# A change to a kernel

A Trainium2 kernel in raw Bass. Each change is traced through the code before it is run; then its result is given, and at the end why.

## The inputs

From the reference program:

~~~python
D_MODEL = 1024
BATCH = 1
SEQ = 512
DEPTH = 2
SSM_WIDTH = D_MODEL // 2
SSM_GROUP = 16
SSM_GROUPS = SSM_WIDTH // SSM_GROUP
SSM_STATE = 64
POOL_WIDTH = D_MODEL // 2
POOL_WINDOWS = (2, 4, 8, 16)
POOL_GROUP = POOL_WIDTH // len(POOL_WINDOWS)
HEAD_DIM = 64
N_HEADS = (D_MODEL // 2) // HEAD_DIM
N_KV_HEADS = 2
GQA_GROUP = N_HEADS // N_KV_HEADS
ATTN_WIDTH = N_HEADS * HEAD_DIM
KV_WIDTH = N_KV_HEADS * HEAD_DIM
BRANCH_WIDTH = D_MODEL // 2
N_BRANCH = 3
CMP_BLOCK = 32
CMP_STRIDE = 16
CMP_HIDDEN = 256
SEL_BLOCK = 64
SEL_TOP = 16
WINDOW = 512
Q_BLOCK = 64
ROPE_THETA = 10000.0
FF_HIDDEN = -(-8 * D_MODEL // (3 * 256)) * 256
DEEPNORM_ALPHA = (2 * DEPTH) ** 0.25
DEEPNORM_BETA = (8 * DEPTH) ** -0.25
LN_EPS = 1e-5
NEG = -1e30
IN_SIZES = (SSM_WIDTH, POOL_WIDTH, ATTN_WIDTH) + (KV_WIDTH,) * 6 + (3 * N_HEADS, N_BRANCH * D_MODEL)
IN_WIDTH = sum(IN_SIZES)
IN_OFFSETS = tuple(sum(IN_SIZES[:i + 1]) for i in range(len(IN_SIZES) - 1))
~~~

The reference program's inputs, by name, type and shape:

~~~text
x: float32 [1, 512, 1024]
positions: int32 [1, 512]
w_in: float32 [2, 1024, 5400]
ssm_a_re: float32 [2, 32, 64]
ssm_a_im: float32 [2, 32, 64]
ssm_log_dt: float32 [2, 32]
ssm_b_re: float32 [2, 32, 64, 16]
ssm_b_im: float32 [2, 32, 64, 16]
ssm_c_re: float32 [2, 32, 16, 64]
ssm_c_im: float32 [2, 32, 16, 64]
ssm_d: float32 [2, 512]
ssm_w_glu: float32 [2, 512, 1024]
pool_w: float32 [2, 4, 128, 128]
pool_scale: float32 [2, 512]
cmp_pos: float32 [2, 2, 32, 64]
cmp_w1: float32 [2, 2, 2048, 256]
cmp_b1: float32 [2, 2, 256]
cmp_w2: float32 [2, 2, 256, 64]
w_branch: float32 [2, 3, 512, 1024]
w_out: float32 [2, 1024, 1024]
ln_g: float32 [2, 2, 1024]
ln_b: float32 [2, 2, 1024]
ffn_w_in: float32 [2, 1024, 5632]
ffn_w_out: float32 [2, 2816, 1024]
~~~

## The kernel

This version passes the check below. Parts that the changes do not touch are left out, as marked.

~~~python
import math
from contextlib import ExitStack
import numpy as np
import concourse.bass as bass
from concourse import mybir
D, S, L, P = 1024, 512, 2, 128
KD = D // P
FF = 2816
KF = FF // P
HD, CH, NCMP, CSTR = 64, 256, 31, 16
NP = 32
SG, SC, SN = 32, 16, 64
# ... lines 13 to 24 left out
NQ = (KF - 2) // 2
NV = 7 * NQ
# ... lines 27 to 35 left out
OF = OO + NO
OG = OF + NF
NSLAB = OG + NG
NST = NSLAB - NV + 4 * NQ
QUADS = OF + 4
# ... lines 41 to 43 left out
FF_OUTS = NQ + 2
# ... lines 45 to 58 left out
def build_program(nc, wstream, w1s, smalls, norms, normrows, consts, xin, xtok, pos, out):
# ... lines 60 to 64 left out
    ADD, SUB, MUL, MAX, MIN = ALU.add, ALU.subtract, ALU.mult, ALU.max, ALU.min
# ... lines 66 to 70 left out
    def place(name, at, shape, dt=f32):
# ... lines 72 to 89 left out
    raw = own("raw", [P, 2, 1024])
# ... lines 91 to 131 left out
    at = big_at + 8192 + 10 * S
# ... lines 133 to 144 left out
    at = big_at + 17408
# ... lines 146 to 153 left out
    at = big_at + 4096
# ... lines 155 to 159 left out
    at = xf_at
# ... lines 161 to 165 left out
    at = big_at + 8192
# ... lines 167 to 179 left out
    at = ys_at
# ... lines 181 to 190 left out
    at = big_at + 12288
# ... lines 192 to 233 left out
    a11 = place("a11", big_at + 15360, [P, 1024])
    a21 = place("a21", ys_at + 2048, [P, 1024])
# ... lines 236 to 241 left out
    with ctx:
        ps = ctx.enter_context(nc.psum_tensor("ps", [P, 8, S], f32))
        def sem(name):
            return ctx.enter_context(nc.semaphore(name))
        raw_loaded = [sem("raw_loaded_even"), sem("raw_loaded_odd")]
        hi_ready, lo_ready, slab_done = sem("hi_ready"), sem("lo_ready"), sem("slab_done")
        act_out_freed, dve_out_freed = sem("act_out_freed"), sem("dve_out_freed")
        x_in = [sem("x_in_%d" % g) for g in range(4)]
        x_hi, x_ready = sem("x_hi"), sem("x_ready")
        consts_in, small_head_in, small_in = sem("consts_in"), sem("small_head_in"), sem("small_in")
        w1_in = [sem("w1_keys_in"), sem("w1_values_in")]
        rope_arg, rope_done = sem("rope_arg"), sem("rope_done")
        toep_zero = sem("toep_zero")
        qgate_psum, qgate_copied, qgate_tok, qgate_tanh = (sem(n) for n in ("qgate_psum", "qgate_copied", "qgate_tok", "qgate_tanh"))
        k_shifted, krot_done = [sem("k_rope_shifted"), sem("k_cmp_shifted")], sem("krot_done")
        vtok_psum, vtok_ready = sem("vtok_psum"), sem("vtok_ready")
        z_perm, z_ready = sem("z_perm"), sem("z_ready")
        z2_in = [sem("z2_keys_in"), sem("z2_values_in")]
        hid_tok, hid_copied, hid_psum, hid_biased, hid_ready = (
            sem(n) for n in ("hid_tok", "hid_copied", "hid_psum", "hid_biased", "hid_ready"))
        kc_psum, kc_ready = sem("kc_psum"), sem("kc_ready")
        masks_ready = sem("masks_ready")
        gelu_arg, gelu_tanh = sem("gelu_arg"), sem("gelu_tanh")
        dt_ready, angle_ready, sincos_ready = (sem(n) for n in ("dt_ready", "angle_ready", "sincos_ready"))
        lam_ready, eph_ready = (sem(n) for n in ("lam_ready", "eph_ready"))
        u_stored, u8_in = sem("u_stored"), [sem("u8_in_%d" % j) for j in range(4)]
        mats_even_ready, vt_psum, vt_ready, ka_psum, ka_copied, k_stored, k_zeroed = (
            sem(n) for n in ("mats_even_ready", "vt_psum", "vt_ready", "ka_psum", "ka_copied", "k_stored", "k_zeroed"))
        mats_ready = [mats_even_ready, sem("mats_odd_ready")]
        vmat_ready = sem("vmat_ready")
        toep_in = [sem("toep_in_even"), sem("toep_in_odd")]
        x_state_psum, x_state_taken, h_ready, y_psum, y8_ready, yt_psum, yfm_in = (sem(n) for n in ("x_state_psum", "x_state_taken", "h_ready", "y_psum", "y8_ready", "yt_psum", "yfm_in"))
        ygelu_ready, ys_hi, ys_ready = sem("ygelu_ready"), sem("ys_hi"), sem("ys_ready")
        qrot_psum, q_shifted, q_ready = sem("qrot_psum"), sem("q_shifted"), sem("q_ready")
        keys_split, keys_moved = sem("keys_split"), sem("keys_moved")
        cs_psum, cs_taken, cs_shift, cs_exp, cs_ready, cs_tpsum, cs_tready = (
            sem(n) for n in ("cs_psum", "cs_taken", "cs_shift", "cs_exp", "cs_ready", "cs_tpsum", "cs_tready"))
        s_psum, s_max, s_exp, s_ratio, p_first, p_second, s_tpsum, pt_first, pt_second, o_psum, o_hi, o_ready = (
            sem(n) for n in ("s_psum", "s_max", "s_exp", "s_ratio", "p_first", "p_second", "s_tpsum", "pt_first", "pt_second", "o_psum", "o_hi", "o_ready"))
        pool_ready, mix_psum, mix_hi_ready, mix_ready = sem("pool_ready"), sem("mix_psum"), sem("mix_hi_ready"), sem("mix_ready")
        glu_tanh, glu_raw, glu_hi, glu_ready = sem("glu_tanh"), sem("glu_raw"), sem("glu_hi"), sem("glu_ready")
        mg_tanh, mg_raw, mg_hi, mg_ready = sem("mg_tanh"), sem("mg_raw"), sem("mg_hi"), sem("mg_ready")
        t_psum, ln_var, ln_sd, ln_scalars, ln_first, ln_second, xt_psum, ln_x = (
# ... lines 285 to 291 stand in the diff
        rows_in, dressed, seeded = sem("rows_in"), sem("dressed"), sem("seeded")
        out_done = sem("out_done")
        block = ctx.enter_context(nc.Block())
        def tile_bank(fh, t):
            return 4 + t if fh == 0 else t
        def turned_bank(half, g):
            return (4, 5, 0, 1)[g] if half == 0 else (6, 7, 2, 3)[g]
        def f_bank(c):
            return (4, 5, 2, 3)[c]
        def quad_banks(q):
            return (6, 7, 4, 5) if q % 2 == 0 else (0, 1, 2, 3)
        def a22(q):
            return a_x[q % 2][:, :]
        def a12(q):
            return a_x[1 - q % 2][:, :]
        def quad_weights(q, v):
            return (a11[:, :], raw[:, 1, :], raw[:, 0, :], a12(q), a21[:, :], raw[:, 1, :], a22(q))[v]
        def quad_hi(w):
            return (wq_h[:, :], whi[:, 0, :], whi[:, 1, :])[w % 3]
        def quad_lo(w):
            return (wq_l[:, :], wlo[:, 0, :], wlo[:, 1, :])[w % 3]
        def quad_slab(l, q, v):
            return l * NSLAB + QUADS + 7 * q + v
        def first_half(buf, q):
            return buf[:, 2 * q + 2:2 * q + 4, 0:256]
        def second_half(buf, q):
            return buf[:, 2 * q + 2:2 * q + 4, 256:512]
        def two(x):
            return x.rearrange("p (f n) -> p f n", f=2)
        def token_view(buf, half, g):
            return buf[:, 2 * half:2 * half + 2, 2 * P * g:2 * P * g + 2 * P].rearrange("p t (m j) -> p m t j", j=P)
        def block_view(buf, half, g):
            return buf[:, 2 * g:2 * g + 2, 2 * P * half:2 * P * half + 2 * P].rearrange("p m (t j) -> p m t j", j=P)
        def b1_bank(i):
            return (0, 4, 0, 2, 4, 0, 2, 4, 0, 2, 0)[i]
        def unit_part(j, u):
            if j == 3 or u < 2:
                return u // 2, 4 * (u % 2), 4 * (u % 2) + 4
            return ((1, 0, 3), (1, 3, 6), (1, 6, 8), (2, 0, 2), (2, 2, 5), (2, 5, 8))[u - 2]
        def sbank(i):
            return 4 if i % 2 == 0 else 0
        def turned_at(i, kv):
            n = P * (i % 8 // 2 + 1)
            return (2, n * kv) if n <= S // 2 else (2 + kv, 0)
        def mix_bank(g):
            return (4, 5, 6, 4)[g]
        def first_slab(j):
            return OAT + 3 * j
        def att_bufs(j):
            return qraws[j % 2], qsh_b if j else qsh_a, pc_b if j else pc_a
        def smv(name, *shape):
            a, b = SM[name]
            v = sm[:, a:b]
            if len(shape) == 2:
                v = v.rearrange("p (a b) -> p a b", a=shape[0])
            return v
        def cnv(name):
            a, b = CN[name]
            return cn[:, a:b]
        def par_c(name, j):
            return smv(name, GP, SC)[:, 4 * j:4 * j + 4, :]
        def over(tab, q, n, j):
            return tab[:, q, 0:n, 4 * j:4 * j + 4].rearrange("p t g -> p g t").unsqueeze(3).to_broadcast([P, 4, n, SC])
        def taps(x, n):
            return x.unsqueeze(2).to_broadcast([P, 4, n, SC])
        v4 = "p (g t c) -> p g t c"
        def bc(ap, axis, n):
            v = ap.unsqueeze(axis)
            shape = list(v.shape)
            shape[axis] = n
            return v.to_broadcast(shape)
        @block.sync
        def _(sp):
            sp.dma_start(raw[:, 0, :], wstream[0, :, :]).then_inc(raw_loaded[0], 16)
            sp.wait_ge(x_hi, 2)
            sp.dma_start(raw[:, 1, :], wstream[1, :, :]).then_inc(raw_loaded[1], 16)
            def load_slab(n, s, skipped):
# ... lines 369 to 382 stand in the diff
                sp.dma_start(a21[:, :], wstream[at + 2, :, :]).then_inc(a21_in, 16)
                if q:
                    sp.wait_ge(lo_ready, quad_slab(l, q - 1, 6) + 3)
                else:
                    sp.wait_ge(t_sum, l * 4 + 4)
                sp.dma_start(a12(q), wstream[at + 1, :, :]).then_inc(a12_in, 16)
            def load_w1(l, m):
                j, part = m // 4, slice(1024 * (m % 4), 1024 * (m % 4) + 1024)
                sp.dma_start(w1[:, j, part], w1s[l * 2 + j, :, part]).then_inc(w1_in[j], 16)
            for l in range(L):
                for c in range(8):
                    load_slab(l * NSLAB + c, c % 2, l * (NSLAB - NST))
                    if c == 2 and l:
                        sp.wait_ge(ln_x, l * 16)
                    if c in (2, 3) and l:
                        for t in (2 * c - 4, 2 * c - 3):
                            sp.dma_start(scr_x[:, t, :], xt[:, t, :]).then_inc(x_stored, 16)
                    if c == 3:
                        sp.wait_ge(slab_done, l * NSLAB + 4)
                    if c in (3, 4, 5, 6):
                        load_w1(l, 2 * c - 6)
                        load_w1(l, 2 * c - 5)
                with sp.Fori(0, (OF + 2 - 8) // 2) as h:
                    for s in range(2):
                        load_slab(l * NSLAB + 8 + h * 2 + s, s, l * (NSLAB - NST))
# ... lines 408 to 414 stand in the diff
                with sp.Fori(0, NG // 2 - (l == L - 1)) as h:
                    for s in range(2):
                        load_slab(l * NSLAB + OG + h * 2 + s, s, (l + 1) * (NSLAB - NST))
            for g in range(4):
                if g % 2 == 0:
                    sp.wait_ge(ln_x, (2 * L - 1) * 8 + g // 2 + 1)
                else:
                    sp.wait_ge(x_ready, 2 * L * 8 + g // 2 + 1)
                cols = slice(2 * P * g, 2 * P * g + 2 * P)
                sp.dma_start(out[:, 0:2, cols], xt[:, 0:2, cols]).then_inc(out_done, 16)
            for t in (2, 3):
                sp.wait_ge(ln_x, (2 * L - 1) * 8 + t + 1)
                sp.dma_start(out[:, t, 0:S], xt[:, t, 0:S]).then_inc(out_done, 16)
                sp.wait_ge(x_ready, 2 * L * 8 + t + 1)
                sp.dma_start(out[:, t, S:], xt[:, t, S:]).then_inc(out_done, 16)
            sp.wait_ge(out_done, 128)
        @block.gpsimd
        def _(pool):
            def wait(signal, value):
                pool.drain()
                pool.wait_ge(signal, value)
                pool.tensor_tensor(carry[:, 0:1], carry[:, 1:2], carry[:, 1:2], ADD)
            head = 3 * GP
            def load_head(l):
                pool.dma_start(sm[:, 0:head], smalls[l, :, 0:head]).then_inc(small_head_in, 16)
            def load_small(l):
                pool.dma_start(sm[:, head:NSM], smalls[l, :, head:NSM]).then_inc(small_in, 16)
            load_head(0)
            pool.memset(toep[:, :, :], 0.0).then_inc(toep_zero, 1)
            pool.memset(carry[:, :], 0.0).then_inc(toep_zero, 1)
            pool.wait_ge(toep_zero, 2)
            wait(x_in[3], 16)
            pool.dma_start(cn[:, :], consts).then_inc(consts_in, 16)
            pool.dma_start(kro[:, 0, :].bitcast(i32), pos.partition_broadcast(P)).then_inc(consts_in, 16)
            pool.dma_start(nrm[:, :, :], norms).then_inc(consts_in, 16)
            load_small(0)
            for j in range(4):
                pool.dma_start(scr_k[j, :, :, 0:P], toep[0:SC, :, :]).then_inc(k_zeroed, 16)
            def tt(o, a, b, op):
                return pool.tensor_tensor(o, a, b, op)
            def cmul(orr, oi, ar, ai, br, bi, t1, t2):
# ... lines 456 to 458 left out
                tt(orr, t1, t2, SUB)
# ... lines 460 to 464 left out
            for l in range(L):
                if l:
                    wait(mix_ready, l * 4 + 1)
                    load_head(l)
                    load_small(l)
                wait(sincos_ready, l + 1)
# ... lines 471 to 475 left out
                    lo, n = slice(1, w + 1), slice(w + 1, 2 * w + 1)
                    pr, pi = bc(php[:, 0, w, :], 1, w), bc(php[:, 1, w, :], 1, w)
                    cmul(php[:, 0, n, :], php[:, 1, n, :], php[:, 0, lo, :], php[:, 1, lo, :], pr, pi, lam[:, 0, lo, :], lam[:, 1, lo, :])
                    pool.drain()
                tt(lam[:, 0, :, :], php[:, 0, :, :], rp[:, :, :], MUL)
                tt(lam[:, 1, :, :], php[:, 1, :, :], rp[:, :, :], MUL).then_inc(lam_ready, 1)
                pool.tensor_copy(eph[:, :, :, 1], php[:, :, 8, :])
                pool.drain()
                w = 1
                while 2 * w < NCH:
                    cmul(st[:, 12, :], st[:, 13, :], eph[:, 0, :, w], eph[:, 1, :, w], eph[:, 0, :, w], eph[:, 1, :, w], st[:, 14, :], st[:, 15, :])
                    pool.drain()
                    w *= 2
                    old, new = slice(0, w), slice(w, 2 * w)
                    cmul(eph[:, 0, :, new], eph[:, 1, :, new], eph[:, 0, :, old], eph[:, 1, :, old],
                         bc(st[:, 12, :], 2, w), bc(st[:, 13, :], 2, w), r8m[:, :, 0:w], r8m[:, :, w:2 * w])
                    pool.drain()
                pool.tensor_copy(r8m[:, :, :], bc(rp[:, 8, :], 2, NCH))
                pool.drain()
                pool.memset(r8m[:, :, 0:1], 0.0).then_inc(eph_ready, 1)
                wait(krot_done, l * 3 + 3)
                pool.wait_ge(kc_psum, l + 1)
                pool.wait_ge(mats_ready[0], l * 2 + 1)
                pool.wait_ge(toep_in[0], l * 32 + 16)
                for rows in (slice(0, HD), slice(HD, P)):
                    pool.dma_start(kro_b[rows, :, :], kro[HD:P, :, :]).then_inc(keys_moved, 16)
                wait(keys_moved, l * 48 + 32)
                pool.dma_start(kro[HD:P, :, :], kro[0:HD, :, :]).then_inc(keys_moved, 16)
                def shift_q(j):
                    slab = first_slab(j - 1)
                    wait(act_out_freed, l * ACT_OUTS + 2 + (slab + 1))
                    q, q_shift, _ = att_bufs(j)
                    for a in range(0, P, HD):
                        h = HD // 2
                        pool.dma_start(q_shift[a:a + h, :], q[a + h:a + HD, :]).then_inc(q_shifted, 16)
                        pool.dma_start(q_shift[a + h:a + HD, :], q[a:a + h, :]).then_inc(q_shifted, 16)
                shift_q(1)
                shift_q(2)
                shift_q(3)
                for t in range(4):
                    wait(slab_done, l * NSLAB + OC + 15 + t // 2 + 3)
                    pool.dma_start(xt[:, t, :], (scr_x if l else xtok)[:, t, :]).then_inc(x_back, 16)
# ... lines 518 to 523 stand in the diff
                for i, (blk, k) in enumerate(blocks):
                    wh = whi[:, slot, blk * P:blk * P + P]
                    wl = wlo[:, slot, blk * P:blk * P + P]
                    pe.matmul(ps[:, bank, :], wh, hi[:, k, :], start=first and i == 0, stop=False)
                    pe.matmul(ps[:, bank, :], wh, lo[:, k, :], start=False, stop=False)
                    m = pe.matmul(ps[:, bank, :], wl, hi[:, k, :], start=False, stop=last and i == len(blocks) - 1)
                return m
            def x_slab(h, c, bank, freed, o):
                pe.wait_ge(lo_ready, h * 2 + (c + 3))
                pe.wait_ge(freed, o)
                products(bank, c % 2, [(k, k) for k in range(KD)], xh, xl).then_inc(slab_done, 1)
            def x_quarter(n, half, g, x_before):
                cols = slice(2 * P * half, 2 * P * half + 2 * P)
                dst = ps[:, 4 + n % 2, cols]
                pe.wait_ge(x_ready, x_before + 4 * half + g + 1)
                for k in (2 * g, 2 * g + 1):
                    opens = k == 0 and half == 0
                    if x_before:
                        wh, wl = whi_end[:, 1 + n % 2, k * P:k * P + P], wlo_end[:, 1 + n % 2, k * P:k * P + P]
                    else:
                        wh, wl = whi[:, n % 2, k * P:k * P + P], wlo[:, n % 2, k * P:k * P + P]
                    pe.matmul(dst, wh, xh[:, k, cols], start=opens, stop=False, skip_group_check=half == 1)
                    pe.matmul(dst, wh, xl[:, k, cols], start=False, stop=False, skip_group_check=half == 1)
                    m = pe.matmul(dst, wl, xh[:, k, cols], start=False, stop=k == KD - 1, skip_group_check=half == 1)
                return m
            def residual(n, fh):
                if n != 2:
                    pe.wait_ge(seeded, (8 * n if n < 2 else 16) + 4 * fh + 4)
                    return
                if fh == 0:
                    pe.wait_ge(x_back, (n // 2 + 1) * 64)
                for t in range(4):
                    for m in range(4):
                        pe.matmul(ps[:, tile_bank(fh, t), P * m:P * m + P], xt[:, t, P * (4 * fh + m):P * (4 * fh + m) + P], ident,
                                  start=m == 0, stop=False, is_transpose=True)
            def token_products(seed, high, low, fh, t, k0, hi, lo, last, parts=(0, 1)):
                dst = ps[:, tile_bank(fh, t), :]
                for q in parts:
                    a, b = hi[:, k0 + q, P * t:P * t + P], lo[:, k0 + q, P * t:P * t + P]
                    wh, wl = high[:, S * q:S * q + S], low[:, S * q:S * q + S]
                    pe.matmul(dst, a, wh, start=False, stop=False, skip_group_check=seed)
                    pe.matmul(dst, a, wl, start=False, stop=False, skip_group_check=seed)
# ... lines 566 to 585 left out
            def to_tokens(n, at, pairs, hi, lo, freed, taken, each, rt):
                for fh in range(2):
# ... lines 588 to 590 left out
                    for s in range(pairs - 3 * fh):
                        c = at + fh * pairs + s
                        pe.wait_ge(lo_ready, c + 3)
# ... lines 594 to 601 left out
                for s in range(3):
                    pe.wait_ge(lo_ready, b - 2 + s + 3)
# ... lines 604 to 617 left out
            def first_slabs():
                pe.wait_ge(lo_ready, 3)
                for g in range(4):
                    x_quarter(0, 0, g, 0)
                pe.wait_ge(lo_ready, 4)
# ... lines 623 to 628 left out
            def first_pair(n, at, rt):
                pe.wait_ge(lo_ready, at + 3)
                for g in range(4):
                    x_quarter(at, 0, g, n * 8)
                pe.wait_ge(lo_ready, at + 4)
# ... lines 634 to 644 left out
            for l in range(L):
# ... lines 646 to 844 left out
                def part_slab(n, k0, k1):
                    if k0 == 0:
                        pe.wait_ge(lo_ready, l * NSLAB + (n + 3))
# ... lines 848 to 870 left out
                for i in range(32):
# ... lines 872 to 891 left out
                    elif j == 3:
# ... lines 893 to 905 left out
                with pe.Fori(0, NGL // 2) as i:
# ... lines 907 to 909 left out
                    for c in range(2):
                        pe.wait_ge(lo_ready, h * 2 + (c + 3))
# ... lines 912 to 916 left out
                for c in range(2 * NC):
# ... lines 918 to 923 left out
                    pe.wait_ge(lo_ready, l * NSLAB + OC + c + 3)
# ... lines 925 to 937 left out
                def quad_product(q, v, bank, hi, lo, opens=False):
                    w = 7 * q + v
                    pe.wait_ge(lo_ready, quad_slab(l, q, v) + 3)
# ... lines 941 to 954 left out
                for q in range(NQ):
                    a, e, c, b = quad_banks(q)
                    done = l * NQ + q
                    pe.wait_ge(ff_out, l * FF_OUTS + q + 1)
                    quad_product(q, 0, a, *x_block(0, 0), opens=True)
                    pe.wait_ge(t_ready, l * 4 + 1)
                    quad_product(q, 1, e, *t_block(0), opens=True)
                    pe.wait_ge(t_ready, l * 4 + 2)
                    pe.wait_ge(quad_act, 5 * done + 1)
                    quad_product(q, 2, c, *t_block(1))
                    quad_product(q, 3, a, *x_block(1, 0))
                    pe.wait_ge(t_ready, l * 4 + 3)
                    pe.wait_ge(quad_act, 5 * done + 3)
                    quad_product(q, 4, c, *t_block(2))
                    quad_product(q, 5, b, *x_block(1, 1))
                    pe.wait_ge(t_ready, l * 4 + 4)
                    pe.wait_ge(quad_added, 2 * done + 1)
# ... lines 972 to 975 left out
        def _(act):
# ... lines 977 to 979 left out
            def split_hi(h, c):
                act.wait_ge(raw_loaded[c % 2], loads(h + (c // 2 + 1)))
                act.wait_ge(slab_done, h * 2 + (c + 1))
                act.activation(whi[:, c % 2, :], raw[:, c % 2, :], ACT.Copy).then_inc(hi_ready, 1)
            def split_end_hi(c, slot, free):
                act.wait_ge(raw_loaded[c % 2], loads(c // 2 + 1))
                act.wait_ge(slab_done, free + 3)
                act.activation(whi_end[:, slot, :], raw[:, c % 2, :], ACT.Copy).then_inc(hi_ready, 1)
            def split_next_hi(c, free):
                act.wait_ge(raw_loaded[c % 2], loads(c // 2 + 1))
                act.wait_ge(slab_done, free + 3)
                act.activation(whi[:, c % 2, :], raw[:, c % 2, :], ACT.Copy).then_inc(hi_ready, 1)
# ... lines 992 to 1070 left out
            for l in range(L):
# ... lines 1072 to 1202 left out
                def b1_out(i):
# ... lines 1204 to 1206 left out
                    elif i < 8 and i % 2 == 0:
# ... lines 1208 to 1331 left out
                        act.activation(gt[:, :], ps[:, 2 * c + 1, :], ACT.Tanh, scale=0.5).then_inc(glu_tanh, 1)
                        act.wait_ge(glu_raw, l * 4 + i * 2 + (c + 1))
                        act.activation(glh[:, ds(i * 2 + c, 1), :].rearrange("p a n -> p (a n)"), gv[:, :], ACT.Copy, scale=0.5).then_inc(glu_hi, 1)
                def merged_hi(pr):
                    act.wait_ge(mg_raw, l * 4 + pr + 1)
                    act.activation(mgh[:, 2 * pr:2 * pr + 2, :], acc[:, :, :], ACT.Copy, scale=0.5 / ALPHA).then_inc(mg_hi, 1)
                for c in range(2 * NC):
                    split_hi(hl_ + OC // 2, c + 1)
                    if c % 5 == 3:
                        slab_out(hl_ + OC // 2, c)
                        act.activation(tg2[:, :, :].rearrange("p b n -> p (b n)"), ps[:, 0:2, :].rearrange("p b n -> p (b n)"), ACT.Tanh, scale=0.5)\
                           .then_inc(mg_tanh, 1)
                    if c % 5 == 0 and c:
                        merged_hi(c // 5 - 1)
                    if l == 0 and c == 2 * NC - 2:
                        act.wait_ge(x_back, 64)
                        seeds(0, (0, 1))
                    if l == 0 and c == 2 * NC - 1:
                        seeds(0, (2, 3))
                for c in range(1, NO - 1):
                    split_hi(0, l * NSLAB + OO + c)
                    if c == 1:
                        merged_hi(3)
                    if c == 2 and l == 0:
                        act.wait_ge(dve_out_freed, l * DVE_OUTS + 4 + DF)
                        seeds(1)
                stage_splits(l * NSLAB + OO, KD // 2, False)
                ln_part(l * 2, l * NSLAB + OF, xt)
                def pair_tanh(i, buf):
                    act.wait_ge(slab_done, l * NSLAB + OF + 2 * i + 3)
                    act.activation(buf[:, :], ps[:, f_bank(2 * i), :], ACT.Tanh, scale=0.5).then_inc(ff_tanh, 1)
                def token_hi(i):
                    act.wait_ge(t_sum, l * 4 + i + 1)
                    act.activation(tok_h[i][:, :, :], tok_f[i][:, :, :], ACT.Copy).then_inc(t_hi, 1)
                def quad_split_hi(q, v):
                    if v > 6:
                        q, v = q + 1, v - 7
                    done, n = l * NQ + q, quad_slab(l, q, v)
                    if q == NQ:
                        act.wait_ge(raw_loaded[v], loads(n // 2 + 1))
                        act.wait_ge(slab_done, n)
                        act.activation(whi[:, v, :], raw[:, v, :], ACT.Copy).then_inc(hi_ready, 1)
# ... lines 1374 to 1381 stand in the diff
                    act.wait_ge(ff_out, l * FF_OUTS + (s + 2 if s < 4 else FF_OUTS))
                    if s < 4:
                        act.wait_ge(slab_done, quad_slab(l, NQ - 1, 1 + s // 2) + 3)
                    act.activation(hh[:, 2 * s:2 * s + 2, :], hid_f[:, 2 * s:2 * s + 2, :], ACT.Copy, scale=0.5 / ALPHA).then_inc(hs_hi, 1)
                for i in range(2):
                    token_hi(i)
                act.wait_ge(t_sum, l * 4 + 4)
                quad_split_hi(0, 0)
                pair_tanh(0, ft)
                quad_split_hi(0, 1)
                for i in range(2, 4):
                    token_hi(i)
                for q in range(NQ):
                    last = q == NQ - 1
                    a, e, c, b = quad_banks(q)
                    done, outs = l * NQ + q, l * FF_OUTS + q + 2
                    quad_split_hi(q, 2)
                    if q == 0:
                        pair_tanh(1, p5)
                    act.wait_ge(slab_done, quad_slab(l, q, 0) + 3)
                    act.activation(ps[:, c, :], ps[:, a, :], ACT.Copy).then_inc(quad_act, 1)
                    quad_split_hi(q, 3)
                    if q:
                        act.wait_ge(gated_second, done)
                    else:
                        act.wait_ge(ff_out, outs)
                    act.wait_ge(slab_done, quad_slab(l, q, 1) + 3)
                    act.activation(p5[:, :], ps[:, e, :], ACT.Copy).then_inc(quad_act, 1)
                    quad_split_hi(q, 4)
                    if last:
                        act.wait_ge(ff_out, outs)
                        act.wait_ge(dressed, l * KD + 4)
                        seeds(0, (0,))
                    act.wait_ge(slab_done, quad_slab(l, q, 2) + 3)
                    act.activation(ps[:, b, :], ps[:, c, :], ACT.Copy).then_inc(quad_act, 1)
                    quad_split_hi(q, 5)
                    if last:
                        seeds(0, (1, 2))
                    quad_split_hi(q, 6)
                    act.wait_ge(ff_out, outs)
                    act.wait_ge(slab_done, quad_slab(l, q, 3) + 3)
                    act.activation(ft[:, :], ps[:, a, :], ACT.Tanh, scale=0.5).then_inc(quad_act, 1)
# ... lines 1424 to 1431 left out
                    act.wait_ge(quad_added, 2 * done + 2)
# ... lines 1433 to 1445 left out
        def _(dve):
            def split_lo(h, c):
                dve.wait_ge(hi_ready, h * 2 + (c + 1))
                dve.tensor_tensor(wlo[:, c % 2, :], raw[:, c % 2, :], whi[:, c % 2, :].bitcast(f32), SUB).then_inc(lo_ready, 1)
            def split_end_lo(c, slot):
                dve.wait_ge(hi_ready, c + 1)
                dve.tensor_tensor(wlo_end[:, slot, :], raw[:, c % 2, :], whi_end[:, slot, :].bitcast(f32), SUB).then_inc(lo_ready, 1)
            def slab_out(h, c):
                dve.wait_ge(slab_done, h * 2 + (c + 3))
            def tt(o, a, b, op):
                return dve.tensor_tensor(o, a, b, op)
            def cmul(orr, oi, ar, ai, br, bi, t1, t2, conj=False, neg_i=False):
# ... lines 1458 to 1460 left out
                tt(orr, t1, t2, ADD if conj else SUB)
# ... lines 1462 to 1465 left out
                if neg_i:
                    return dve.scalar_tensor_tensor(oi, t1, -1.0, t2, MUL, SUB)
                return tt(oi, t1, t2, SUB if conj else ADD)
            def cmul4(orr, oi, ar, ai, br, bi, t, conj=False, taken=None):
# ... lines 1470 to 1476 left out
                tt(orr, t[0], t[1], ADD if conj else SUB)
                return tt(oi, t[2], t[3], SUB if conj else ADD)
            def turns(x, k):
                dve.tensor_scalar(k, x, 1.0 / (2 * math.pi), MAGIC, MUL, ADD)
                dve.drain()
                dve.tensor_scalar(k, k, MAGIC, None, SUB)
# ... lines 1483 to 1493 left out
            def first_stats(done):
                dve.wait_ge(slab_done, done)
                for t in range(4):
                    dve.bn_stats(lnst[:, t, 0, :], ps[:, tile_bank(0, t), :])
            def second_stats(n, t, done):
                if t < 3:
                    dve.wait_ge(t_psum, n * 3 + t + 1)
                else:
                    dve.wait_ge(slab_done, done)
# ... lines 1503 to 1515 left out
            def last_scalars(t):
# ... lines 1517 to 1523 left out
                dve.tensor_scalar(xt[:, t, 0:S], ps[:, tile_bank(0, t), :], lnmv[:, t, 0:1], lnrs[:, t:t + 1], SUB, MUL).then_inc(ln_first, 1)
# ... lines 1525 to 1532 left out
            def halves(n, half, g, rt, last):
# ... lines 1534 to 1546 left out
                tt(block_view(xl, half, g), x, hi.bitcast(f32), SUB).then_inc(x_ready, 1)
            def ln_part(n, next_slab, rt):
                def first_columns(half):
                    for t in (2 * half, 2 * half + 1):
                        x = dve.tensor_scalar(rt[:, t, 0:S], ps[:, tile_bank(0, t), :], lnmv[:, t, 0:1], lnrs[:, t:t + 1], SUB, MUL)
# ... lines 1552 to 1580 left out
            dve.memset(tiny[:, 0:1], 0.0).then_inc(lo_ready, 2)
# ... lines 1582 to 1603 left out
            for q in range(4):
# ... lines 1605 to 1608 left out
                tt(xl[:, v[0], v[1]].rearrange(four, j=P), x, xh[:, v[0], v[1]].rearrange(four, j=P).bitcast(f32), SUB).then_inc(x_ready, 2)
# ... lines 1610 to 1612 left out
            for l in range(L):
# ... lines 1614 to 1655 left out
                def coefficients():
                    dve.wait_ge(lam_ready, l + 1)
                    dve.tensor_scalar(st[:, 5, :], lam[:, 0, 1, :], 1.0, None, SUB)
# ... lines 1659 to 1721 left out
                def key_parts():
# ... lines 1723 to 1728 left out
                    for v in range(2):
                        x = tt(k_low[v][:, :, :], whole[v][:, :, :], k_high[v][:, :, :].bitcast(f32), SUB)
# ... lines 1731 to 1809 left out
                def query_low(j):
                    q = att_bufs(j)[0]
                    dve.drain()
                    for v in range(2):
                        rows, other = slice(HD * v, HD * v + HD), slice(HD - HD * v, P - HD * v)
                        x = tt(q_parts[j][v][other, :], q[rows, :], q_parts[j][v][rows, :].bitcast(f32), SUB)
# ... lines 1816 to 1825 left out
                def compressed_shift(j):
# ... lines 1827 to 1830 left out
                    tt(pc[:, :, :, :], pc[:, :, :, :], per_column(mc), SUB).then_inc(cs_shift, 1)
# ... lines 1832 to 1858 left out
                def heads_low(j):
                    dve.wait_ge(o_hi, l * 4 + (j + 1))
                    tt(nsl[:, j, :], ps[:, 7, :], nsh[:, j, :].bitcast(f32), SUB).then_inc(o_ready, 1)
# ... lines 1862 to 1872 left out
                def gelu_low(j):
                    dve.wait_ge(ys_hi, l * 4 + (j + 1))
                    dve.scalar_tensor_tensor(ysl[:, j, :].rearrange("p (n t) -> p n t", t=TAP), ygt[:, :].rearrange("p (t n) -> p n t", n=NCH), 0.5,
                                             ysh[:, j, :].rearrange("p (n t) -> p n t", t=TAP).bitcast(f32), MUL, SUB).then_inc(ys_ready, 1)
# ... lines 1877 to 1893 left out
                def pool_means(g):
# ... lines 1895 to 1898 left out
                    dve.scalar_tensor_tensor(pla[:, g, w:S], v[:, w:S], 1.0 / w, upool[:, g, w:S], MUL, SUB)
                    dve.drain()
                    return tt(pla[:, g, 0:w], v[:, 0:w], upool[:, g, 0:w], SUB)
                def mix_low(g):
                    dve.wait_ge(mix_hi_ready, l * 4 + (g + 1))
                    dve.scalar_tensor_tensor(pll[:, g, :], ps[:, mix_bank(g), :], smv("psc")[:, g:g + 1], plh[:, g, :].bitcast(f32), MUL, SUB)\
# ... lines 1905 to 1955 left out
                with dve.Fori(0, NGL // 2) as i:
                    h = hl_ + OGL // 2 + i
                    for c in range(2):
# ... lines 1959 to 1963 left out
                        dve.scalar_tensor_tensor(gll[:, o, :].rearrange("p a n -> p (a n)"), gv[:, :], 0.5,
                                                 glh[:, o, :].rearrange("p a n -> p (a n)").bitcast(f32), MUL, SUB).then_inc(glu_ready, 1)
                        dve.drain()
                        dve.memset(tiny[:, 0:1], 0.0).then_inc(dve_out_freed, 2)
                def low_parts(pr):
                    dve.wait_ge(mg_hi, l * 4 + pr + 1)
                    dve.scalar_tensor_tensor(mgl[:, 2 * pr:2 * pr + 2, :], acc[:, :, :], 0.5 / ALPHA, mgh[:, 2 * pr:2 * pr + 2, :].bitcast(f32), MUL, SUB)\
# ... lines 1971 to 2005 left out
                            low_parts(3)
                    split_end_lo(b, 0)
                    if not last:
                        split_end_lo(b + 1, 1)
                stage(l * NSLAB + OO, KD // 2, True)
                ln_part(l * 2, l * NSLAB + OF, xt)
                def dress(i, step):
                    cols = slice(i * P, i * P + P)
                    if step == 0:
                        tt(xt[:, :, cols], xt[:, :, cols], bc(gain_rows[:, cols], 1, 4), MUL)
                    else:
                        dve.drain()
                        tt(xt[:, :, cols], xt[:, :, cols], bc(shift_rows[:, cols], 1, 4), ADD).then_inc(dressed, 1)
                def x_quadrant(kb, half):
                    return xg[:, 2 * half:2 * half + 2, S * kb:S * kb + S].rearrange("p t (m j) -> p m t j", j=P)
                def t_view(i):
                    return tok_f[i][:, :, :].rearrange("p m (t j) -> p m t j", j=P)
                def token_lo(i):
                    dve.wait_ge(t_hi, l * 4 + i + 1)
                    tt(tok_l[i][:, :, :], tok_f[i][:, :, :], tok_h[i][:, :, :].bitcast(f32), SUB).then_inc(t_ready, 1)
                def pair_out(i, buf):
                    dve.wait_ge(ff_tanh, l * 2 + i + 1)
                    dve.scalar_tensor_tensor(buf[:, :], buf[:, :], 1.0, ps[:, f_bank(2 * i), :], ADD, MUL)
                    dve.drain()
                    dve.wait_ge(slab_done, l * NSLAB + OF + 2 * i + 4)
                    tt(hid_f[:, i, :], buf[:, :], ps[:, f_bank(2 * i + 1), :], MUL).then_inc(ff_out, 1)
                def quad_split_lo(q, v):
                    if v > 6:
                        q, v = q + 1, v - 7
                    dve.wait_ge(hi_ready, quad_slab(l, q, v) + 1)
                    if q == NQ:
                        tt(wlo[:, v, :], raw[:, v, :], whi[:, v, :].bitcast(f32), SUB).then_inc(lo_ready, 1)
                        return
                    w = 7 * q + v
                    tt(quad_lo(w), quad_weights(q, v), quad_hi(w).bitcast(f32), SUB).then_inc(lo_ready, 1)
                def sum_1(q):
                    dve.drain()
                    dve.wait_ge(a22_in, 16 * (l * NQ + q + 1))
                    dve.wait_ge(a21_in, 16 * (l * NQ + q + 1))
                    tt(raw[:, 1, :], a21[:, :], a22(q), ADD).then_inc(w_sums, 1)
                def sum_2(q):
# ... lines 2047 to 2059 stand in the diff
                    dve.wait_ge(slab_done, quad_slab(l, q, 4) + 3)
                    tt(second_half(hid_f, q), two(p5[:, :]), two(ps[:, c, :]), ADD).then_inc(quad_added, 1)
                def second_gate(q):
                    b = quad_banks(q)[3]
                    dve.wait_ge(slab_done, quad_slab(l, q, 5) + 3)
                    tt(first_half(hid_f, q), two(p5[:, :]), two(ps[:, b, :]), ADD).then_inc(quad_added, 1)
                def first_gated(q):
                    a = quad_banks(q)[0]
                    dve.wait_ge(quad_act, 5 * (l * NQ + q) + 4)
                    dve.scalar_tensor_tensor(ft[:, :], ft[:, :], 1.0, ps[:, a, :], ADD, MUL)
                def second_gated(q):
                    dve.wait_ge(quad_act, 5 * (l * NQ + q) + 5)
                    dve.scalar_tensor_tensor(first_half(hid_f, q), two(p5[:, :]), 1.0, first_half(hid_f, q), ADD, MUL).then_inc(gated_second, 1)
                def second_out(q):
                    dve.drain()
                    tt(second_half(hid_f, q), first_half(hid_f, q), second_half(hid_f, q), MUL)
                def first_out(q):
                    c = quad_banks(q)[2]
                    dve.drain()
                    dve.wait_ge(slab_done, quad_slab(l, q, 6) + 3)
                    tt(first_half(hid_f, q), two(ft[:, :]), two(ps[:, c, :]), MUL).then_inc(ff_out, 1)
                def hidden_lo(s):
                    dve.wait_ge(hs_hi, l * (KF // 2) + s + 1)
                    part = slice(2 * s, 2 * s + 2)
                    dve.scalar_tensor_tensor(hl[:, part, :], hid_f[:, part, :], 0.5 / ALPHA, hh[:, part, :].bitcast(f32), MUL, SUB)\
                       .then_inc(hs_ready, 1)
                tt(t_view(0), x_quadrant(0, 1), x_quadrant(0, 0), SUB).then_inc(t_sum, 1)
                dve.drain()
                tt(t_view(1), x_quadrant(1, 1), t_view(0), SUB).then_inc(t_sum, 1)
                tt(t_view(2), x_quadrant(1, 1), x_quadrant(0, 1), SUB).then_inc(t_sum, 1)
                dve.drain()
                tt(t_view(3), x_quadrant(1, 0), t_view(1), SUB).then_inc(t_sum, 1)
                sum_1(0)
                token_lo(0)
                quad_split_lo(0, 0)
                pair_out(0, ft)
                sum_2(0)
                quad_split_lo(0, 1)
                token_lo(1)
                for q in range(NQ):
                    last = q == NQ - 1
                    if q:
                        second_gated(q - 1)
                    quad_split_lo(q, 2)
                    if q:
                        second_out(q - 1)
# ... lines 2106 to 2116 stand in the diff
                    if q == 3:
                        dve.wait_ge(rows_in, (l + 1) * 32)
                    if 3 <= q < 7:
                        dress(q - 3, 0)
                        dress(q - 3, 1)
                    quad_split_lo(q, 5)
                    quad_split_lo(q, 6)
                    first_gated(q)
                    second_up(q)
                    if not last:
                        sum_1(q + 1)
                    quad_split_lo(q, 7)
                    if last:
                        hidden_lo(0)
                    else:
                        sum_2(q + 1)
                    second_gate(q)
                    quad_split_lo(q, 8)
                    if last:
                        hidden_lo(1)
                second_gated(NQ - 1)
                second_out(NQ - 1)
                first_out(NQ - 1)
                hidden_lo(2)
                hidden_lo(3)
                def out_extra(c):
                    if c < KF // 2 - 2:
                        hidden_lo(c + 2)
                    if c < 6:
                        dress(c + 2, 0)
                        dress(c + 2, 1)
                stage(l * NSLAB + OG, KF // 2, last=l == L - 1, c0=2, extra=out_extra)
                ln_part(l * 2 + 1, (l + 1) * NSLAB, xt)
def packed(v):
    f = np.float32
    w_in, w_br = v["w_in"], v["w_branch"]
    heads = np.concatenate([np.r_[h * HD:(h + 1) * HD] for j in range(4) for h in (j, j + 4)])
    stream = np.zeros((L, NST, P, 8, P), f)
    def chunks(w, cols):
        return w[:, cols].reshape(-1, P, len(cols)).transpose(1, 0, 2)
    for l in range(L):
        n = 0
# ... lines 2159 to 2213 left out
        assert n == NST
# ... lines 2215 to 2273 left out
    return {"wstream": stream.reshape(L * NST, P, 1024), "w1s": w1s, "smalls": sm, "norms": norms, "normrows": normrows, "consts": cn,
# ... lines 2275 to 2286 left out
~~~

## The check

Each version is built for the chip and then run in the instruction-level simulator with its race detector on. The run must end, and the outputs must be finite and agree with the reference within bounds. A version can fail by a data race, a semaphore race, a deadlock, NaN or inf, wrong values, a read of memory that it has not written, or a refusal by the build. The simulator fills memory that was never written with NaN and refuses most reads of bytes that still belong to an earlier tile.

## Change 1, to the kernel above

~~~diff
--- before.py
+++ after.py
@@ -285,7 +285,7 @@
             sem(n) for n in ("t_psum", "ln_var", "ln_sd", "ln_scalars", "ln_first", "ln_second", "xt_psum", "ln_x"))
         ff_tanh, ff_out = sem("ff_tanh"), sem("ff_out")
         a11_in, a12_in, a21_in, a22_in = (sem(n) for n in ("a11_in", "a12_in", "a21_in", "a22_in"))
-        w_sums, t_sum, t_hi, t_ready = (sem(n) for n in ("w_sums", "t_sum", "t_hi", "t_ready"))
+        w_sums, p_sums, t_sum, t_hi, t_ready = (sem(n) for n in ("w_sums", "p_sums", "t_sum", "t_hi", "t_ready"))
         quad_act, quad_added, gated_second = (sem(n) for n in ("quad_act", "quad_added", "gated_second"))
         hs_hi, hs_ready = sem("hs_hi"), sem("hs_ready")
         x_stored, x_back = sem("x_stored"), sem("x_back")
@@ -369,14 +369,14 @@
                 sp.wait_ge(lo_ready, n + 3)
                 sp.dma_start(raw[:, s, :], wstream[ds(n + (2 - skipped), 1), :, :].rearrange("a p n -> p (a n)")).then_inc(raw_loaded[s], 16)
             def load_quad(l, q):
-                at, done = l * NST + QUADS + 4 * q, 4 * (l * NQ + q)
+                at, done = l * NST + QUADS + 4 * q, 2 * (l * NQ + q)
                 if q == 0:
                     sp.wait_ge(slab_done, l * NSLAB + OF + 2)
                 else:
-                    sp.wait_ge(w_sums, done - 1)
+                    sp.wait_ge(p_sums, done - 1)
                 sp.dma_start(a11[:, :], wstream[at, :, :]).then_inc(a11_in, 16)
                 if q:
-                    sp.wait_ge(w_sums, done)
+                    sp.wait_ge(p_sums, done)
                 sp.dma_start(a22(q), wstream[at + 3, :, :]).then_inc(a22_in, 16)
                 if q:
                     sp.wait_ge(lo_ready, quad_slab(l, q - 1, 4) + 3)
@@ -408,7 +408,7 @@
                 for q in range(NQ):
                     load_quad(l, q)
                 at = l * NST + QUADS + 4 * NQ
-                sp.wait_ge(w_sums, 4 * (l + 1) * NQ)
+                sp.wait_ge(p_sums, 2 * (l + 1) * NQ)
                 sp.dma_start(raw[:, 0, :], wstream[at, :, :]).then_inc(raw_loaded[0], 16)
                 sp.wait_ge(lo_ready, quad_slab(l, NQ - 1, 5) + 3)
                 sp.dma_start(raw[:, 1, :], wstream[at + 1, :, :]).then_inc(raw_loaded[1], 16)
@@ -518,6 +518,13 @@
                 wait(mg_ready, l * 4 + 4)
                 for r, rows in enumerate((gain_rows, shift_rows)):
                     pool.dma_start(rows[:, :], normrows[l, r, :].partition_broadcast(P)).then_inc(rows_in, 16)
+                for q in range(NQ):
+                    done = l * NQ + q
+                    wait(w_sums, 2 * done + 2)
+                    pool.wait_ge(a12_in, 16 * (done + 1))
+                    pool.wait_ge(lo_ready, quad_slab(l, q, 1) + 3)
+                    tt(a21[:, :], a11[:, :], a21[:, :], SUB).then_inc(p_sums, 1)
+                    tt(raw[:, 1, :], a12(q), raw[:, 0, :], SUB).then_inc(p_sums, 1)
         @block.tensor
         def _(pe):
             def products(bank, slot, blocks, hi, lo, first=True, last=True):
@@ -1374,8 +1381,10 @@
                         return
                     if v in (0, 3, 6):
                         act.wait_ge({0: a11_in, 3: a12_in, 6: a22_in}[v], 16 * (done + 1))
+                    elif v < 3:
+                        act.wait_ge(w_sums, 2 * done + v)
                     else:
-                        act.wait_ge(w_sums, 4 * done + {1: 1, 2: 2, 4: 3, 5: 4}[v])
+                        act.wait_ge(p_sums, 2 * done + v - 3)
                     act.wait_ge(slab_done, n)
                     act.activation(quad_hi(7 * q + v), quad_weights(q, v), ACT.Copy).then_inc(hi_ready, 1)
                 def hidden_hi(s):
@@ -2047,13 +2056,6 @@
                     dve.drain()
                     dve.wait_ge(a11_in, 16 * (l * NQ + q + 1))
                     tt(raw[:, 0, :], raw[:, 1, :], a11[:, :], SUB).then_inc(w_sums, 1)
-                def sum_3(q):
-                    dve.drain()
-                    tt(a21[:, :], a11[:, :], a21[:, :], SUB).then_inc(w_sums, 1)
-                def sum_4(q):
-                    dve.drain()
-                    dve.wait_ge(a12_in, 16 * (l * NQ + q + 1))
-                    tt(raw[:, 1, :], a12(q), raw[:, 0, :], SUB).then_inc(w_sums, 1)
                 def second_up(q):
                     c = quad_banks(q)[2]
                     dve.wait_ge(quad_act, 5 * (l * NQ + q) + 2)
@@ -2106,11 +2108,9 @@
                     else:
                         pair_out(1, p5)
                         token_lo(2)
-                    sum_3(q)
                     quad_split_lo(q, 3)
                     if q:
                         first_out(q - 1)
-                    sum_4(q)
                     quad_split_lo(q, 4)
                     if q == 0:
                         token_lo(3)
~~~

### Trace

1. Hunks in order.
 - Semaphores: `p_sums` added beside `w_sums`.
 - `load_quad`: `done` becomes `2 * (l * NQ + q)`; the `a11` and `a22(q)` loads wait on `p_sums`, not `w_sums`.
 - End of quads: the load into `raw[:, 0, :]` waits `p_sums` at `2 * (l + 1) * NQ`.
 - Pool: new loop over q; waits on `w_sums`, `a12_in`, `lo_ready`; writes `a21` and `raw[:, 1, :]`; increments `p_sums` twice.
 - ACT `quad_split_hi`: v 1, 2 wait `w_sums`; v 4, 5 wait `p_sums`.
 - DVE: `sum_3` and `sum_4` deleted.
 - DVE loop: their two calls deleted; `quad_split_lo(q, 3)` and `(q, 4)` keep their places.

2. Counts. `w_sums` now gets two increments per quad, from `sum_1` and `sum_2`. For done = 0, ACT v1 waits 1 and v2 waits 2; Pool waits 2. `p_sums` gets two per quad: v4 waits `2*0 + 4 - 3` = 1 and v5 waits 2. For done = 5, v4 waits 11 and v5 waits 12. In `load_quad`, q = 1 of layer 0 gives done = 2: `a11` waits 1 (`a21 = a11 - a21` finished) and `a22` waits 2. The tail wait for l = 0 is 2*NQ, the layer's full total. Each semaphore is raised by one engine, and the skill's GPSIMD queue is strict FIFO. The counts agree.

3. Could the new waits form a cycle? Pool at q needs `sum_2(q)`, the `a12(q)` load and `lo_ready` of v1. `sum_2(q)` needs `a11`, whose load needs only the preceding quad's `p_sums`. `a12(q)` needs `lo_ready` of (q-1, 6), or `t_sum` for q = 0. At q = 0, v0 and v1 need `a11`, `a21`, `a22`; none needs `p_sums` of quad 0. For q > 0, DVE runs `quad_split_lo(q - 1, 7)` and `(q - 1, 8)`, which are v0 and v1 of the next quad, and these wait ACT on `a11_in` and `w_sums`, not on Pool's work of quad q. Before the loop Pool waits `mg_ready` and issues the row loads, which `dress` needs only at q = 3. No cycle appears in the printed lines.

4. Is Pool's arithmetic legal and initialized? `a11`, `a21`, `a12(q)` and `raw` are SBUF; GPSIMD touches no PSUM here. `a21` was loaded before `sum_1` read it (`a21_in`), and `w_sums` covers that; `a11` is covered by `sum_2`'s `a11_in` wait; `a12(q)` by `a12_in`; `raw[:, 0, :]` by `w_sums` at `2 * done + 2`. The second Pool instruction reads `a12` and `raw[:, 0]`, not the `a21` just written, so no Pool-to-Pool read lies between them. The following `wait` drains. Closed.

5. Pool's writes against older readers. `raw[:, 1, :]` was the v1 operand, read by ACT (hi) and DVE (lo). `pool.wait_ge(lo_ready, quad_slab(l, q, 1) + 3)` is raised by the v1 low split, itself behind v1's `hi_ready`. `sum_2`, which also reads `raw[:, 1]`, precedes by `w_sums`. The old `a21` is read only by `sum_1`. Closed by those two waits.

6. Later DVE writes against Pool's reads. `sum_1(q + 1)` writes `raw[:, 1, :]` and `sum_2(q + 1)` writes `raw[:, 0, :]`. Both come after `quad_split_lo(q, 5)` on DVE, which waits for v5's `hi_ready`; ACT gave that only after `p_sums` at `2 * done + 2`. Pool's second sum had therefore finished. The `a21` reload waits `lo_ready` of (q - 1, 4), which needs `p_sums` for v4. Closed.

7. Now the DMA loads released by `p_sums`. `a11` for q + 1 waits `p_sums` = 2*(done + 1) - 1. Readers of `a11(q)`: the v0 splits, `sum_2`, the first Pool sum. Pool's v1 `lo_ready` wait covers v0 by count and `w_sums` covers `sum_2`. Closed.

8. `a22(q + 1)`: which buffer is it? `a22(q)` is `a_x[q % 2]` and `a12(q)` is `a_x[1 - q % 2]`. For q = 0, `a12(0)` = `a_x[1]`, and `a22(1)` = `a_x[1]`: the same bytes. Readers of `a12(0)`: Pool's second sum, and the v3 splits, since `quad_weights` at v = 3 is `a12(q)`. ACT reads it in `act.activation(quad_hi(7 * q + v), quad_weights(q, v), ACT.Copy)` and DVE in `quad_split_lo(q, 3)`.
 Question: does anything hold the DMA of `a22(1)` until v3's splits have finished? SP does `sp.wait_ge(p_sums, done)` with done = 2. Pool reaches 2 after `w_sums` >= 2, `a12_in` >= 16 and `lo_ready` of v1. None of these includes v3: v1's low split comes two splits before v3's. SP's other waits on the way are `p_sums` >= 1 and the earlier `t_sum` wait for `a12(0)`. The wait for `lo_ready` of (0, 4), which would cover v3, comes after `a22(1)` has been issued.
 Before the change this was closed by DVE order: `quad_split_lo(q, 3)` stood ahead of `sum_4(q)`, so its fourth `w_sums` increment came after v3's low split, and v3's hi through `hi_ready`. Moving the sum to Pool removed that edge and nothing printed replaces it.

9. Timing does not mend it. ACT's v3 split waits `act.wait_ge(slab_done, n)` for a product of the tensor engine and follows the `quad_act` copy and the v2 split; DVE's v3 comes after `pair_out(1, p5)` and `token_lo(2)` at q = 0. Pool needs only v1 done, then runs. The DMA of `a22(1)` can therefore be in flight while v3 is still being read. A middle quad has the same shape: at q = 3, `a22(4)` = `a_x[0]` = `a12(3)`.

10. The tail load. `sp.wait_ge(p_sums, 2 * (l + 1) * NQ)` releases a DMA into `raw[:, 0, :]`. That slot is the v2 operand (`quad_weights` index 2), read by ACT and DVE. The last quad's Pool sum waits only for v1's `lo_ready`, so v2's splits are not ordered before this DMA either. Formerly `quad_split_lo(q, 2)` preceded `sum_4` on DVE. A second instance of the same loss.

11. Weighing. Counts, deadlock freedom, initialization and Pool's own writes all close. The unordered pair met first is the DMA of `a22(1)` into `a_x[1]` against the v3 reads of `a12(0)` by ACT and DVE; the `raw[:, 0, :]` load at the end of the layer comes second. The missing edge exists on every schedule; stale or overwritten weights would be its consequence, but the race detector would meet the conflict earlier. The forecast is a data race.

Verdict before the run: it fails with a data race (chance of passing: 8 in 100).

### Result

The version failed with a data race.

~~~text
RaceCondition: Single-core race (core 0)
WRITE(a_x1_178) without proper synchronization with prior op READ(a_x1_178) which is Activation instruction #437, but this WRITE is only synchronized with Activation instructions through #431. The current op is SDMA packets on HWDGE queue of SP (qSPDynamicHW) engines 0,1,2,3,4,5,6,7,8,9,10,11,12,13,14,15 (#83 on engine 0).
Prior Instruction I-13246 : ACT Activation wait:S[slab_done]>=73 out=[dt.float32r@wq_h_179_set:[[1024, 128], [1, 1024]]] in=[dt.float32@a_x1_178_set:[[1024, 128], [1, 1024]], 0, 1, 0] func=ActivationFunctionType.Copy  update:S[hi_ready]++1
Current Instruction I-250 :  SP DMACopy wait:S[p_sums]>=2 out=[dt.float32@a_x1_178_set:[[1024, 128], [1, 1024]]] in=[dt.float32@wstream_set+10092544:[[1024, 128], [1, 1024]]] queue=qSPDynamicHW mode=Copy oob_is_err=True cce_op=AluOpType.bypass single_packet=False ant_dge_precooked=True  update:S[a22_in]+=16
~~~

## Trying a fix

Step 8 found it: the `a22(1)` load, waiting `p_sums` >= 2, overwrites `a_x[1]`, which ACT #437, the v3 split into `wq_h`, reads; SP is ordered only through #431. Pool must wait for v3's low split; that one place also mends step 10's tail load.

~~~diff
--- before.py
+++ after.py
@@ -523,5 +523,5 @@
                     wait(w_sums, 2 * done + 2)
                     pool.wait_ge(a12_in, 16 * (done + 1))
-                    pool.wait_ge(lo_ready, quad_slab(l, q, 1) + 3)
+                    pool.wait_ge(lo_ready, quad_slab(l, q, 3) + 3)
                     tt(a21[:, :], a11[:, :], a21[:, :], SUB).then_inc(p_sums, 1)
                     tt(raw[:, 1, :], a12(q), raw[:, 0, :], SUB).then_inc(p_sums, 1)
~~~

DVE raises `lo_ready` in order, so v3's count covers the low splits of v0 to v3 and, through `hi_ready`, ACT's reads. `p_sums` carries that to both SP loads. No cycle appears: v3 needs `a12_in`, not quad q's `p_sums`, and DVE's v4 split follows v3. The chief risk is a conflict in later quads, at the layer's end or in left-out lines that the first failure hid. A pass is likely. Chance of passing: 88 in 100.

The patched version passed the check.

The pass confirms the cure in the simulator; the patched version was not run on a chip. The tail load's part was never tested alone.

"Pool must wait" is too strong: SP could wait on `lo_ready` before each load. The patch orders more than needed: `tt(a21[:, :], a11[:, :], a21[:, :], SUB)` could follow v1. Both sums stay on Pool, but lose their possible overlap with the v2 and v3 splits.

## Why change 1 failed

The rule, from code and message: a DMA may overwrite a buffer only after waits or explicit drains on its issuing queue that together imply that every engine read of the old bytes has finished. DVE's program order used to supply this: the semaphore count of its last sum also stood for the splits ahead of it.

On the chip the v3 split could read the wrong weights: the Trainium skill ("Trainium Architecture — The Big Picture") says that engines run in parallel and synchronize only through semaphores. The failing version was not run on a chip.

The trace in hindsight. Step 8 decided it, and the message names its pair. Its list of SP's other waits leaves out `slab_done` before the `a11(0)` load and the waits of the earlier slab loads; none of them covers v3.

Step 9 is false in "Pool needs only v1 done": Pool also needs `w_sums` >= `2 * done + 2` and `a12_in` >= `16 * (done + 1)`, as step 8 itself listed. Step 10 repeats it in "waits only for v1's `lo_ready`". Neither wait adds an order with v2 or v3, so the finding stands.

Step 3 is incomplete in "needs only the preceding quad's `p_sums`". For q > 0 it holds: Pool's wait for the preceding quad's `a12_in` already implies the waits that SP passed before that load. For q = 0 the `a11` load waits for `slab_done` at `l * NSLAB + OF + 2` instead, which closes no cycle.

Step 10's second fault, `raw[:, 0, :]` against v2, is not in the message. By the printed code it stood in the failing version. The pass also settles the deadlock question of step 3 for the simulator.

To carry over. When a sum moves from one engine's queue to another, list every later write that its semaphore releases, and check that the end of each read of the overwritten buffer, under all its alternating names, is still implied by that wait or by another wait or an explicit drain ahead of the write. Program order on the old engine may have covered readers that the sum itself does not touch.
